# A change to a kernel

A Trainium2 kernel in Tile for eight cores. Each change is traced through the code before it is run; then its result is given, and at the end why.

## The inputs

From the reference program:

~~~python
D_MODEL = 1024
BATCH = 1
SEQ = 2048
DEPTH = 1
GRID_W = 64
D_MIX = D_MODEL
D_ATT = D_MIX // 2
D_HG = D_MIX - D_ATT
ATT_HEADS = 8
ATT_HEAD_DIM = D_ATT // ATT_HEADS
HG_HEADS = 4
HG_HEAD_DIM = D_HG // HG_HEADS
WIN_ROWS_MAX = 8
WIN_COLS = 16
Q_BLOCK_W = 16
K_BLOCK_W = 32
HG_CHUNK = 64
IN_WIDTHS = (D_ATT, D_ATT, D_ATT, D_ATT, D_HG, D_HG, D_HG, D_HG, D_HG)
D_IN = sum(IN_WIDTHS)
LN_EPS = 1e-5
RMS_EPS = 1e-6
DEEPNORM_ALPHA = (2.0 * DEPTH) ** 0.25
DEEPNORM_BETA = (8.0 * DEPTH) ** -0.25
kernel_name = "hymba_natten_hgrn2_deepnorm_encoder"
_first_inputs = setup_float32
_narrow_inputs = setup_float32
~~~

The reference program's inputs, by name, type and shape, before any split over the cores:

~~~text
x: bfloat16 [1, 2048, 1024]
w_in: bfloat16 [1, 1024, 4608]
b_in: bfloat16 [1, 4608]
rpb: bfloat16 [1, 8, 15, 31]
lb_fwd_logits: bfloat16 [2, 512]
lb_bwd_logits: bfloat16 [2, 512]
hg_norm_gain: bfloat16 [1, 512]
w_out: bfloat16 [1, 1024, 1024]
b_out: bfloat16 [1, 1024]
ln_gain: bfloat16 [1, 1024]
ln_bias: bfloat16 [1, 1024]
~~~

## The kernel

This version passes the check below.

~~~python
import ml_dtypes
import numpy as np
import concourse.bass as bass
from concourse import mybir
from concourse.libnrt import PhysicalAddress, get_dma_mask_from_physical, logical_to_physical_core_id
BF = mybir.dt.bfloat16
F32 = mybir.dt.float32
U16 = mybir.dt.uint16
ACT = mybir.ActivationFunctionType
ALU = mybir.AluOpType
ALPHA = 2.0 ** 0.25
RANKS = [list(range(8))]
POOL = [mybir.EngineType.Pool]
SEG = 451
def input_shard_spec():
    return {"x": (None, ("core_a", "core_b", "hbm"), None)}
def physical(arm, r):
    base = arm.logical - arm.logical % 8
    return logical_to_physical_core_id(base + r, arm.node_id_4, trn_type="TRN2")
def send(cc, arm, r, dst, src, sem):
    phys = physical(arm, r)
    pa = PhysicalAddress.from_phys(phys, node_id=arm.node_id_4)
    cc.remote_dma(dst, src, remote_sem=sem, pid=pa.pnc, routing_id=pa.rid,
                  dma_engine_mask=get_dma_mask_from_physical(int(arm) % 128, phys))
def arrivals(arm, senders):
    return sum(get_dma_mask_from_physical(physical(arm, r), int(arm) % 128).bit_count() for r in senders)
def window_table():
    t = np.full((8, 2, 2, 32, 2, 2, 9, 40), 1e30, np.float32)
    for c in range(8):
        halo = [4 * (c - 1 if c else 1) + i for i in range(4)], [4 * (c + 1 if c < 7 else 6) + i for i in range(4)]
        rows = halo[0] + [4 * c + i for i in range(4)] + halo[1]
        for q in range(2):
            for rr in range(2):
                row0 = min(max(4 * c + 2 * q + rr - 4, 0), 24)
                for s in range(9):
                    if not row0 <= rows[2 * q + s] < row0 + 8 or (c in (0, 7) and s == 8):
                        continue
                    for jp in range(2):
                        for cc in range(32):
                            col0 = min(max(32 * jp + cc - 8, 0), 48) - 24 * jp
                            t[c, rr, :, cc, q, jp, s, col0:col0 + 16] = 0.0
    return t.reshape(8, 128, 4 * 9 * 40).astype(ml_dtypes.bfloat16)
def kernel(tc, ins, outs):
    nc = tc.nc
    x, w_in, w_out = ins["x"][0], ins["w_in"][0], ins["w_out"][0]
    out = outs[0][0]
    pid = nc.sync.partition_id()
    pid_g = nc.gpsimd.partition_id()
    nc.scalar.preload_act_table_set("exp_and_others")
    flip = np.zeros((128, 128), ml_dtypes.bfloat16)
    for p in range(128):
        flip[p, p // 32 * 32 + 31 - p % 32] = 1.0
    flip_d = nc.inline_tensor(flip)
    ident_d = nc.inline_tensor(np.eye(128, dtype=ml_dtypes.bfloat16))
    win_d = nc.inline_tensor(window_table())
    s_i, t_i = np.arange(128)[:, None], np.arange(128)[None, :]
    tri_d = nc.inline_tensor(np.stack([s_i <= t_i, s_i >= t_i], 1).astype(np.uint16))
    vd = nc.dram_tensor("vd", [3, 256, 512], BF)
    rpb_d = nc.dram_tensor("rpb_pad", [4096], BF)
    with tc.sbuf_pool(name="sb", bufs=1) as sb, tc.sbuf_pool(name="wp", bufs=4) as wp, \
            tc.sbuf_pool(name="wk", bufs=2) as wk, \
            tc.psum_pool(name="pj", bufs=2) as pj, tc.psum_pool(name="pa", bufs=2) as pa_, \
            tc.psum_pool(name="pm", bufs=2) as pm, tc.psum_pool(name="pb", bufs=1) as pb, tc.manual_schedule():
        V, S, G, T, D = nc.vector, nc.scalar, nc.gpsimd, nc.tensor, nc.sync
        def tile(name, shape, dt=BF, tag=None):
            return sb.tile(shape, dt, name=name, tag=tag or name)
        def collective(outs):
            return tc.collective(replica_groups=RANKS, shared_outs=outs, sems=1, alternate_barrier_sems=True)
        G.dma_start(rpb_d[0:32], ins["rpb"][0].rearrange("a b c -> (a b c)")[0:32])
        G.dma_start(rpb_d[32:3752], ins["rpb"][0].rearrange("a b c -> (a b c)"))
        G.dma_start(rpb_d[3752:3816], ins["rpb"][0].rearrange("a b c -> (a b c)")[0:64])
        xt = tile("xt", [128, 2, 1024])
        ident = tile("ident", [128, 128])
        for i in range(2):
            D.dma_start(xt[:, i], x[i * 128:(i + 1) * 128, :])
        D.dma_start(ident[:], ident_d[:])
        def load_w(i, src=w_in, parts=1):
            w_view = src.rearrange("(k p) c -> p k c", p=128)
            t = wp.tile([128, 8, 512], BF, name="w")
            n = 512 // parts
            for h in range(parts):
                D.dma_start(t[:, :, n * h:n * h + n], w_view[:, :, i * 512 + n * h:i * 512 + n * h + n])
            return t
        w_zf = load_w(5, parts=2)
        prow = tile("prow", [56, 128])
        S.dma_start(prow[0:36], ins["b_in"][0].rearrange("(r f) -> r f", f=128))
        S.dma_start(prow[36:44], ins["lb_fwd_logits"].rearrange("l (r f) -> (l r) f", f=128))
        S.dma_start(prow[44:52], ins["lb_bwd_logits"].rearrange("l (r f) -> (l r) f", f=128))
        S.dma_start(prow[52:56], ins["hg_norm_gain"][0].rearrange("(r f) -> r f", f=128))
        w_zb = load_w(6, parts=2)
        segr = tile("segr", [128, 4, SEG], tag="kbT")
        for hh in range(2):
            for r in range(2):
                src = bass.AP(rpb_d, 32 + hh * 465 + (1 - r) * 31 - 24, [[1, 32], [930, 4], [1, SEG]])
                D.dma_start(segr[r * 64 + hh * 32:r * 64 + hh * 32 + 32], src)
        w_v = load_w(2)
        bv = tile("bv", [128, 2, 512])
        D.dma_start(bv[:, 0], ins["b_in"][0:1, 1024:1536].to_broadcast([128, 512]))
        w_k = load_w(1)
        lnp = tile("lnp", [128, 2, 1024])
        bout = tile("bout", [1, 1024])
        D.dma_start(bout[:], ins["b_out"][0:1, :])
        D.dma_start(bv[:, 1], ins["b_in"][0:1, 3584:4096].to_broadcast([128, 512]))
        flips = tile("flips", [128, 128])
        G.dma_start(flips[:], flip_d[:])
        win = tile("win", [128, 2, 2, 9, 40])
        G.dma_start(win[:].rearrange("p q a b c -> p (q a b c)"), win_d[bass.ds(pid_g, 1)].rearrange("o p f -> (o p) f"))
        tri = tile("tri", [128, 2, 128], U16)
        G.dma_start(tri[:], tri_d[:])
        qz = tile("qz", [128, 4, 2, 4, 2, 32])
        G.memset(qz[:], 0.0)
        am = tile("am", [128, 2, 4, 2, 128])
        G.memset(am[:], 0.0)
        ones = tile("ones", [128, 1024])
        G.memset(ones[:], 1.0)
        mean = tile("mean", [128, 128])
        V.memset(mean[:], 1.0 / 128)
        eps = tile("eps", [128, 2], F32)
        V.memset(eps[:, 0:1], 1e-6)
        V.memset(eps[:, 1:2], 1e-5)
        xT = tile("xT", [128, 8, 256])
        for i in range(2):
            ps = pj.tile([128, 8, 128], BF, name="pj")
            for k in range(8):
                T.transpose(ps[:, k], xt[:, i, k * 128:(k + 1) * 128], ident[:])
            (S.copy if i else V.tensor_copy)(xT[:, :, 128 * i:128 * i + 128], ps[:])
        xs = tile("xs", [128, 2, 1024])
        V.tensor_scalar(xs[:], xt[:], ALPHA, None, ALU.mult)
        pps = pm.tile([128, 56], BF, name="tr", tag="misc")
        T.transpose(pps[:], prow[:], ident[0:56, 0:56])
        par = tile("par", [128, 56], F32)
        V.tensor_copy(par[:], pps[:])
        half = tile("half", [128, 36], F32)
        V.tensor_scalar(half[:], par[:, 0:36], 0.5, None, ALU.mult)
        qbias = tile("qbias", [128, 4], F32)
        V.tensor_scalar(qbias[:], par[:, 0:4], -0.125, None, ALU.mult)
        hgain = tile("hgain", [128, 2, 4], F32)
        V.tensor_scalar(hgain[:, 0], par[:, 52:56], 0.5, None, ALU.mult)
        V.tensor_tensor(hgain[:, 1], hgain[:, 0], par[:, 32:36], ALU.mult)
        lbt = tile("lbt", [128, 2, 4], F32)
        for d in range(2):
            V.tensor_tensor(lbt[:, d], par[:, 36 + 8 * d:40 + 8 * d], par[:, 40 + 8 * d:44 + 8 * d], ALU.subtract)
        S.activation(lbt[:], lbt[:], ACT.Tanh, scale=0.5)
        c0 = tile("c0", [128, 8], F32)
        c1 = tile("c1", [128, 8], F32)
        c1n = tile("c1n", [128, 8], F32)
        lbf = lbt[:].rearrange("p a b -> p (a b)")
        V.tensor_scalar(c0[:], lbf, 0.25, 0.75, ALU.mult, ALU.add)
        V.tensor_scalar(c1[:], lbf, -0.25, 0.25, ALU.mult, ALU.add)
        V.tensor_scalar(c1n[:], lbf, 0.25, -0.25, ALU.mult, ALU.add)
        early = {"n": 0}
        def bank(shape):
            early["n"] += 1
            if early["n"] > 12 or early["n"] % 2 == 0:
                return pj.tile(shape, F32, name="pj")
            return pa_.tile(shape, F32, name="sc")
        def col_pair(w, h, evac, between=None):
            ps = bank([128, 2, 256])
            for c in range(2):
                if c and between:
                    between()
                col = (2 * h + c) * 128
                for k in range(8):
                    T.matmul(ps[:, c], lhsT=w[:, k, col:col + 128], rhs=xT[:, k, :], start=(k == 0), stop=(k == 7))
            for c in range(2):
                evac(2 * h + c, ps[:, c])
        def proj_T(w, evac):
            for h in range(2):
                col_pair(w, h, evac)
        def proj_tok(w, evac):
            for i in range(2):
                ps = bank([128, 512])
                for k in range(8):
                    T.matmul(ps[:], lhsT=xT[:, k, i * 128:(i + 1) * 128], rhs=w[:, k, :], start=(k == 0), stop=(k == 7))
                evac(i, ps[:])
        big0 = tile("big0", [128, 2, 2, 1024], F32)
        th = big0[:, 0].rearrange("p d (h t) -> p d h t", h=4)
        lf = big0[:, 1]
        kk = tile("kk", [128, 2, 4, 256])
        big1 = tile("big1", [128, 2, 2050], F32)
        P = big1[:, 0].rearrange("p (d t) -> p d t", d=2)
        xx = big1[:, 1, 0:2048].rearrange("p (d b t) -> p d b t", d=2, b=16)
        Ep = tile("Ep", [128, 2, 1024])
        Em = tile("Em", [128, 2, 1024])
        dd = tile("dd", [128, 2, 32], F32)
        ee = tile("ee", [128, 2, 32], F32)
        gg = tile("gg", [128, 2, 8], F32)
        Fa = tile("Fa", [128, 2, 8, 2], F32)
        Fb = tile("Fb", [128, 2, 8, 2], F32)
        D2 = tile("D2", [128, 2, 8], F32)
        tot = tile("tot", [128, 8], F32)
        km = kk[:].rearrange("p d h (b t) -> p d (h b) t", b=2)
        kx = Em[:].rearrange("p d (b t) -> p d b t", t=128)
        kb = tile("kb", [128, 2, 8, 128])
        kl = tile("kl", [128, 2, 4, 128], tag="sd")
        def gate_proj(d, w, between=None):
            def evac(p, ps):
                hd = 4 * d + p
                S.activation(th[:, d, p], ps, ACT.Tanh, scale=0.5, bias=half[:, 20 + hd:21 + hd])
                V.tensor_scalar(kk[:, d, p], th[:, d, p], c1n[:, hd:hd + 1], c1[:, hd:hd + 1], ALU.mult, ALU.add)
            col_pair(w, 0, evac)
            if between:
                between()
            col_pair(w, 1, evac)
        def gate_scan(d):
            for p in range(4):
                hd = 4 * d + p
                S.activation(lf[:, d, p * 256:(p + 1) * 256], th[:, d, p], ACT.Ln, scale=c1[:, hd:hd + 1], bias=c0[:, hd:hd + 1])
            V.memset(P[:, d, 0:1], 0.0)
            V.tensor_tensor_scan(P[:, d, 1:1025], ones[:], lf[:, d], 0.0, ALU.mult, ALU.add)
            p32 = P[:, d, 0:1024].rearrange("p (b t) -> p b t", t=32)[:, :, 0]
            p32n = P[:, d, 1:1025].rearrange("p (b t) -> p b t", t=32)[:, :, 31]
            V.tensor_tensor(dd[:, d], p32n, p32, ALU.subtract)
            view = P[:, d, 1:1025] if d == 0 else P[:, d, 0:1024]
            ref = P[:, d, 0:1024].rearrange("p (b t) -> p b t", t=64)[:, :, 32:33].to_broadcast([128, 16, 64])
            V.tensor_tensor(xx[:, d], view.rearrange("p (b t) -> p b t", t=64), ref, ALU.subtract)
        def gate_exp(d):
            xf = xx[:, d].rearrange("p b t -> p (b t)")
            S.activation(Em[:, d], xf, ACT.Exp, scale=-1.0 if d == 0 else 1.0)
            S.activation(ee[:, d], dd[:, d], ACT.Exp)
            S.activation(Ep[:, d], xf, ACT.Exp, scale=1.0 if d == 0 else -1.0)
        def gate_keys(d):
            V.tensor_scalar(Em[:, d], Em[:, d], 1e17, None, ALU.min)
            V.tensor_tensor(kk[:, d].rearrange("p h t -> p (h t)"), kk[:, d].rearrange("p h t -> p (h t)"), Em[:, d], ALU.mult)
            e4 = ee[:, d].rearrange("p (b t) -> p b t", t=4)
            V.tensor_tensor(gg[:, d], e4[:, :, 1], e4[:, :, 2], ALU.mult)
            V.tensor_copy(Fa[:, d, :, 0], e4[:, :, 0])
            V.tensor_tensor(Fa[:, d, :, 1], e4[:, :, 0], gg[:, d], ALU.mult)
            V.tensor_copy(Fb[:, d, :, 1], e4[:, :, 3])
            V.tensor_tensor(Fb[:, d, :, 0], e4[:, :, 3], gg[:, d], ALU.mult)
            V.tensor_tensor(D2[:, d], Fa[:, d, :, 1], e4[:, :, 3], ALU.mult)
            fac = (Fb, Fa)[d][:, d].rearrange("p b c -> p (b c)").unsqueeze(2).to_broadcast([128, 16, 64])
            V.tensor_tensor(kb[:, d].rearrange("p b (c t) -> p (b c) t", c=2), km[:, d].rearrange("p b (c t) -> p (b c) t", c=2), fac, ALU.mult)
            V.tensor_tensor(kl[:, d], kb[:, d].rearrange("p (h b) t -> p h b t", b=2)[:, :, d],
                            D2[:, d].rearrange("p (h b) -> p h b", b=2)[:, :, 1 - d:2 - d].to_broadcast([128, 4, 128]), ALU.mult)
        def gate_late(d):
            near, far = slice(64 - 64 * d, 128 - 64 * d), slice(64 * d, 64 * d + 64)
            V.tensor_copy(kx[:, d, :, near], km[:, d, :, near])
            V.tensor_tensor(kx[:, d, :, far], km[:, d, :, far], gg[:, d].unsqueeze(2).to_broadcast([128, 8, 64]), ALU.mult)
            V.tensor_scalar(Ep[:, d], Ep[:, d], 1e17, None, ALU.min)
        seg = tile("seg", [128, 4, SEG])
        bias = tile("bias", [128, 2, 2, 4, 9, 40])
        def attention_seg(ps_):
            for p in ps_:
                ps = pm.tile([128, SEG], F32, name="flip", tag="misc")
                T.matmul(ps[:], lhsT=flips[:], rhs=segr[:, p], start=True, stop=True)
                V.tensor_copy(seg[:, p], ps[:])
        def attention_bias(eng, pid_e, q):
            first, last = ((8 - pid_e) >> 3) * (8 * 31), ((14 - pid_e) >> 3) * (8 * 31)
            parts = ((0, 4, first), (4, 9, None)) if q == 0 else ((0, 2, first), (2, 6, None), (6, 9, last))
            a = seg[:]
            for jp in range(2):
                for s0, s1, shift in parts:
                    off = a.offset + (s0 + 2) * 31 + 8 - 8 * jp
                    if shift is first:
                        off = off + shift
                    elif shift is last:
                        off = off - 8 * 31 + shift
                    src = bass.AP(a.tensor, off, [list(a.ap[0]), [SEG, 4], [31, s1 - s0], [1, 40]])
                    w = win[:, q, jp, s0:s1].unsqueeze(1).to_broadcast([128, 4, s1 - s0, 40])
                    eng.tensor_tensor(bias[:, q, jp, :, s0:s1], w, src, ALU.subtract)
        gate_proj(0, w_zf)
        w_qa = load_w(0)
        gate_proj(1, w_zb, lambda: attention_seg((0, 1)))
        S.preload_act_table_set("natural_log_exp_and_others")
        attention_seg((2, 3))
        attention_bias(G, pid_g, 0)
        gate_scan(0)
        vn = tile("vn", [128, 2, 512])
        proj_tok(w_v, lambda i, ps: V.tensor_tensor(vn[:, i], ps, bv[:, 0], ALU.add))
        kT = tile("kT", [128, 12, 4, 64])
        kown = kT[:, 4:8]
        halo_k = kT[:, 0:4], kT[:, 8:12]
        halo_v = vd[0], vd[2]
        VJ = tile("VJ", [128, 2, 3, 2, 512])
        w_i = load_w(7)
        D.dma_start(vd[1].rearrange("(t p) f -> p t f", p=128), vn[:])
        def load_v(q):
            for g in range(3):
                for jp in range(2):
                    D.dma_start(VJ[0:120, q, g, jp], bass.AP(vd, ((2 * q + 3 * g) * 64 + 24 * jp) * 512, [[64 * 512, 3], [512, 40], [1, 512]]))
        gate_scan(1)
        w_qh = load_w(4)
        def evac_k(p, ps):
            S.activation(kT[:, 4:8, p, :], ps.rearrange("p (r c) -> p r c", r=4), ACT.Identity, bias=par[:, 4 + p:5 + p])
        col_pair(w_k, 0, evac_k)
        gate_exp(0)
        col_pair(w_k, 1, evac_k)
        with collective([*halo_k, *halo_v]) as cc:
            (sem,) = cc.sems
            for arm in tc.SwitchCoreId(POOL, n=128):
                me = arm.logical % 8
                tos = [(to, side) for to in range(8) for side in range(2)
                       if me == ((to - 1 if to else 1), (to + 1 if to < 7 else 6))[side]]
                for to, side in tos:
                    send(cc, arm, to, halo_k[side], kown, sem)
                for to, side in tos:
                    send(cc, arm, to, halo_v[side], vd[1], sem)
            attention_bias(G, pid_g, 1)
            for arm in tc.SwitchCoreId(POOL, n=128):
                me = arm.logical % 8
                froms = [(me - 1) if me else 1, (me + 1) if me < 7 else 6]
                cc.wait_inc(sem, 2 * arrivals(arm, froms), acquire=[*halo_k, *halo_v])
        gate_exp(1)
        gate_keys(0)
        load_v(0)
        def evac_q(p, ps):
            for hh in range(2):
                sl = slice(hh * 64, hh * 64 + 64)
                S.activation(qz[sl, p, :, :, hh], ps[sl].rearrange("p (r j c) -> p j r c", r=4, j=2), ACT.Identity, scale=-0.125, bias=qbias[sl, p:p + 1])
        proj_T(w_qa, evac_q)
        w_ga = load_w(3)
        load_v(1)
        w_gh = load_w(8)
        gate_keys(1)
        kbT = tile("kbT", [128, 2, 8, 128])
        Ls = tile("Ls", [128, 8, 130])
        def token_major(d):
            ps = pm.tile([128, 4, 2, 128], BF, name="tr", tag="misc")
            for h in range(4):
                for b in range(2):
                    T.transpose(ps[:, h, b], kl[:, d, h] if b == d else kb[:, d, 2 * h + b], ident[:])
            S.copy(kbT[:, d], ps[:].rearrange("p h b t -> p (h b) t"))
        ih = tile("ih", [128, 2, 512])
        def evac_i(i, ps):
            V.tensor_tensor(ih[:, i], ps, bv[:, 1], ALU.add)
            token_major(i)
        proj_tok(w_i, evac_i)
        wo = [load_w(0, w_out)]
        for d in range(2):
            ps = pm.tile([128, 4, 128], F32, name="L", tag="misc")
            for h in range(4):
                for b in range(2):
                    T.matmul(ps[:, h], lhsT=kbT[:, d, 2 * h + b], rhs=ih[:, b, h * 128:(h + 1) * 128], start=(b == 0), stop=(b == 1))
            S.copy(Ls[:, 4 * d:4 * d + 4, 0:128], ps[:])
            d2 = D2[:, d].rearrange("p (b t) -> p b t", t=2)
            V.tensor_tensor(tot[:, 4 * d:4 * d + 4], d2[:, :, 0], d2[:, :, 1], ALU.mult)
        V.tensor_copy(Ls[:, :, 128], tot[:])
        V.tensor_tensor(Ls[:, :, 129], tot[:], Ls[:, :, 128], ALU.subtract)
        RL = tile("RL", [128, 8, 130])
        with collective([RL[:]]) as cc:
            (sem,) = cc.sems
            for arm in tc.SwitchCoreId(POOL, n=128):
                me = arm.logical % 8
                for hd in range(8):
                    send(cc, arm, hd, RL[:, me if hd < 4 else 7 - me], Ls[:, hd], sem)
                cc.wait_inc(sem, arrivals(arm, range(8)), acquire=[RL[:]])
        S.preload_act_table_set("exp_and_others")
        oT = tile("oT", [128, 8, 256])
        sg = tile("sg", [128, 2, 4, 256])
        att = {}
        def block(n):
            return n // 8, n % 8 // 2, n % 2
        def scores(n):
            q, p, jp = block(n)
            sc = pa_.tile([128, 9, 40], F32, name="sc")
            lhsT = qz[:, p, jp, 2 * q:2 * q + 2].rearrange("p r h c -> p (r h c)")
            T.matmul(sc[:], lhsT=lhsT, rhs=kT[:, 2 * q:2 * q + 9, p, 24 * jp:24 * jp + 40], start=True, stop=True)
            s = wk.tile([128, 360], F32, name="s")
            mx = wk.tile([128, 1], F32, name="mx", bufs=3)
            V.tensor_tensor_reduce(s[:], sc[:].rearrange("p a b -> p (a b)"),
                                   bias[:, q, jp, p].rearrange("p a b -> p (a b)"),
                                   1.0, 3e38, ALU.add, ALU.min, mx[:])
            pr = wk.tile([128, 360], BF, name="pr", bufs=4)
            sm = wk.tile([128, 1], F32, name="sm", bufs=3)
            S.activation(pr[:], s[:], ACT.Exp, scale=-1.0, bias=mx[:], accum_out=sm[:])
            att[n] = (pr, sm)
        def scale(n):
            pr, sm = att[n]
            rs = wk.tile([128, 1], F32, name="rs", bufs=3)
            V.reciprocal(rs[:], sm[:])
            dg = wk.tile([128, 128], BF, name="dg", bufs=3)
            V.tensor_scalar(dg[:], ident[:], rs[:], None, ALU.mult)
            att[n] = (pr, dg)
        def flip_p(n):
            pr, dg = att[n]
            pt = pb.tile([128, 3, 128], F32, name="pt")
            for g in range(3):
                T.matmul(pt[0:120, g], lhsT=pr[:, g * 120:(g + 1) * 120], rhs=dg[:], start=True, stop=True)
            pts = wk.tile([128, 3, 128], BF, name="pts")
            S.copy(pts[0:120], pt[0:120])
            att[n] = pts
        def values(n):
            q, p, jp = block(n)
            pts = att.pop(n)
            if n % 4 == 0:
                att["pv"] = pb.tile([128, 2, 2, 2, 2, 32], F32, name="pv")
            elif n == 14:
                att["pv"] = pa_.tile([128, 2, 2, 2, 2, 32], F32, name="pv", tag="sc")
            pv = att["pv"]
            for g in range(3):
                T.matmul(pv[:, p % 2, :, :, jp].rearrange("p h r c -> p r h c"), lhsT=VJ[0:120, q, g, jp, p * 128:(p + 1) * 128],
                         rhs=pts[0:120, g].rearrange("p (r h c) -> p r h c", h=2, r=2), start=(g == 0), stop=(g == 2))
            if n % 4 == 3 or n == 13:
                t = slice(128 * q, 128 * q + 128)
                ps = slice(p - 1, p + 1) if n < 12 else slice(p, p + 1)
                for hh in range(2):
                    sl = slice(hh * 64, hh * 64 + 64)
                    V.tensor_tensor(oT[sl, ps, t], pv[sl, ps.start % 2:ps.start % 2 + ps.stop - ps.start, hh].rearrange("p a r j c -> p a (r j c)"), sg[sl, 0, ps, t], ALU.mult)
        qh = tile("qh", [128, 4, 256])
        qm = Ep[:].rearrange("p d (b t) -> p d b t", t=128)
        qb = tile("qb", [128, 2, 8, 128])
        aoff = tile("aoff", [128, 4, 2, 128], tag="vn")
        sd = tile("sd", [128, 8, 128])
        def evac_qh(p, ps):
            S.activation(qh[:, p], ps, ACT.Identity, bias=par[:, 16 + p:17 + p])
        def queries(d):
            V.tensor_tensor(Ep[:, d], qh[:].rearrange("p h t -> p (h t)"), Ep[:, d], ALU.mult)
        def block_queries(d):
            fac = (Fa, Fb)[d][:, d].rearrange("p b c -> p (b c)").unsqueeze(2).to_broadcast([128, 16, 64])
            G.tensor_tensor(qb[:, d].rearrange("p b (c t) -> p (b c) t", c=2), qm[:, d].rearrange("p b (c t) -> p (b c) t", c=2), fac, ALU.mult)
        def near_scores(d, hp):
            ps = pm.tile([128, 4, 128], F32, name="A", tag="misc")
            for b in range(4):
                for c in range(2):
                    t = slice(64 * c, 64 * c + 64)
                    T.matmul(ps[:, b, t], lhsT=(km if c == d else kx)[:, d, 4 * hp + b], rhs=qm[:, d, 4 * hp + b, t], start=True, stop=True)
            V.copy_predicated(am[:, d, 2 * hp:2 * hp + 2].rearrange("p a b c -> p (a b) c"), tri[:, d:d + 1].to_broadcast([128, 4, 128]), ps[:])
        def far_scores(hp):
            ps = pm.tile([128, 2, 2, 128], F32, name="A", tag="misc")
            for h2 in range(2):
                h = 2 * hp + h2
                for d in range(2):
                    T.matmul(ps[:, h2, d], lhsT=kb[:, d, 2 * h + d], rhs=qb[:, d, 2 * h + 1 - d], start=True, stop=True)
            S.copy(aoff[:, 2 * hp:2 * hp + 2], ps[:])
        def scaled_states(d):
            for h in range(4):
                V.tensor_scalar(sd[:, 4 * d + h], SI[:, 4 * d + h], D2[:, d, 2 * h + d:2 * h + d + 1], None, ALU.mult)
        po = {}
        def recur_out(b):
            po[b] = pj.tile([128, 4, 128], F32, name="pj")
            for h in range(4):
                e = slice(h * 128, h * 128 + 128)
                o = po[b][:, h]
                T.matmul(o, lhsT=ih[:, b, e], rhs=am[:, 0, h, b], start=True, stop=False)
                T.matmul(o, lhsT=ih[:, b, e], rhs=am[:, 1, h, b], start=False, stop=False)
                T.matmul(o, lhsT=ih[:, 1 - b, e], rhs=aoff[:, h, 1 - b], start=False, stop=False)
                for d in range(2):
                    st = SI if b == d else sd
                    T.matmul(o, lhsT=st[:, 4 * d + h], rhs=qb[:, d, 2 * h + b], start=False, stop=(d == 1))
        rms, og = {}, {}
        def norm_square(b):
            rms[b] = wk.tile([128, 512], BF, name="sq")
            S.activation(rms[b][:], po[b][:].rearrange("p a b -> p (a b)"), ACT.Square)
            og[b] = wk.tile([128, 512], F32, name="og")
            V.tensor_tensor(og[b][:].rearrange("p (h t) -> p h t", h=4), po[b][:], sg[:, 1, :, b * 128:b * 128 + 128], ALU.mult)
        def norm_mean(b):
            ms = pj.tile([128, 512], F32, name="pj")
            T.matmul(ms[:], lhsT=mean[:], rhs=rms[b][:], start=True, stop=True)
            rs = wk.tile([128, 512], F32, name="ln")
            S.activation(rs[:], ms[:], ACT.Ln, bias=eps[:, 0:1])
            S.activation(rs[:], rs[:], ACT.Exp, scale=-0.5)
            V.tensor_tensor(oT[:, 4:8, b * 128:b * 128 + 128], og[b][:].rearrange("p (h t) -> p h t", h=4), rs[:].rearrange("p (h t) -> p h t", h=4), ALU.mult)
        def evac_g(path, row):
            def evac(p, ps):
                t = wk.tile([128, 512], F32, name="og")[:, 0:256]
                hb = wk.tile([128, 512], BF, name="sq")[:, 0:256]
                S.activation(t, ps, ACT.Tanh, scale=0.5, bias=half[:, row + p:row + p + 1])
                if path:
                    S.activation(hb, ps, ACT.Identity, scale=hgain[:, 0, p:p + 1], bias=hgain[:, 1, p:p + 1])
                else:
                    S.activation(hb, ps, ACT.Identity, scale=0.5, bias=half[:, row + p:row + p + 1])
                V.scalar_tensor_tensor(sg[:, path, p], t, 1.0, hb, ALU.add, ALU.mult)
            return evac
        wo.append(load_w(1, w_out))
        for i, nme in enumerate(("ln_gain", "ln_bias")):
            D.dma_start(lnp[:, i], ins[nme][0:1, :].to_broadcast([128, 1024]))
        ST = tile("ST", [128, 8, 128], F32)
        STb = tile("STb", [128, 8, 128])
        dec = tile("dec", [128, 8], F32)
        SI = tile("SI", [128, 8, 128])
        def incoming_states():
            G.memset(ST[:, 0], 0.0)
            G.tensor_tensor(dec[:], RL[:, :, 128], RL[:, :, 129], ALU.add)
            for i in range(7):
                G.tensor_tensor(ST[:, i + 1], ST[:, i], dec[:, i:i + 1].to_broadcast([128, 128]), ALU.mult)
                G.tensor_tensor(ST[:, i + 1], ST[:, i + 1], RL[:, i, 0:128], ALU.add)
        def exchange_states():
            S.copy(STb[:], ST[:])
            with collective([SI[:]]) as cc:
                (sem,) = cc.sems
                for arm in tc.SwitchCoreId(POOL, n=128):
                    me = arm.logical % 8
                    for r in range(8):
                        send(cc, arm, r, SI[:, me], STb[:, r if me < 4 else 7 - r], sem)
                block_queries(0)
                block_queries(1)
                for arm in tc.SwitchCoreId(POOL, n=128):
                    cc.wait_inc(sem, arrivals(arm, range(8)), acquire=[SI[:]])
        held = {}
        def columns(w, p, evac):
            h, c = divmod(p, 2)
            if "late" in held:
                held.pop("late")()
            if c == 0:
                held["ps"] = pj.tile([128, 2, 256], F32, name="pj")
            ps = held["ps"]
            for k in range(8):
                T.matmul(ps[:, c], lhsT=w[:, k, p * 128:p * 128 + 128], rhs=xT[:, k, :], start=(k == 0), stop=(k == 7))
            if c:
                evac(2 * h, ps[:, 0])
                held["late"] = lambda: evac(2 * h + 1, ps[:, 1])
        y = {}
        recv = [tile(f"recv{i}", [128, 8, 1024], tag=f"big{i}") for i in range(2)]
        out_v = out.rearrange("(r i p) c -> r i p c", i=2, p=128)
        def project(i, ks, hfs=(0, 1)):
            last = 3 if i else 7
            for hf in hfs:
                if (i, hf) not in y:
                    y[i, hf] = pj.tile([128, 512], F32, name="pj") if i else pm.tile([128, 512], F32, name="y", tag="misc")
                    T.matmul(y[i, hf][:], lhsT=ident[:], rhs=xs[:, i, hf * 512:hf * 512 + 512], start=True, stop=False)
                    T.matmul(y[i, hf][:], lhsT=ones[0:1, 0:128], rhs=bout[:, hf * 512:hf * 512 + 512], start=False, stop=False)
                for k in ks:
                    T.matmul(y[i, hf][:], lhsT=oT[:, k, i * 128:(i + 1) * 128], rhs=wo[hf][:, k], start=False, stop=(k == last))
        ln = {}
        def ln_stats(i):
            st = wk.tile([128, 2, 6], F32, name="st")
            for hf in range(2):
                V.bn_stats(st[:, hf], y[i, hf][:])
            mv = wk.tile([128, 2], F32, name="mv")
            V.bn_aggr(mv[:], st[:].rearrange("p a b -> p (a b)"))
            rstd = wk.tile([128, 1], F32, name="rstd")
            S.activation(rstd[:], mv[:, 1:2], ACT.Ln, bias=eps[:, 1:2])
            S.activation(rstd[:], rstd[:], ACT.Exp, scale=-0.5)
            ln[i] = (mv, rstd)
        def ln_affine(eng, i, n_, c):
            eng.tensor_tensor(n_, n_, lnp[:, 0, c], ALU.mult)
            eng.tensor_tensor(recv[i][:, 0, c], n_, lnp[:, 1, c], ALU.add)
        def ln_first():
            mv, rstd = ln[0]
            nb = wk.tile([128, 1], F32, name="nb")
            V.scalar_tensor_tensor(nb[:], mv[:, 0:1], -1.0, rstd[:], ALU.mult, ALU.mult)
            n_ = wk.tile([128, 1024], BF, name="n")
            for hf in range(2):
                c = slice(512 * hf, 512 * hf + 512)
                S.activation(n_[:, c], y[0, hf][:], ACT.Identity, scale=rstd[:], bias=nb[:])
                ln_affine(V, 0, n_[:, c], c)
        def ln_last():
            mv, rstd = ln[1]
            n_ = wk.tile([128, 1024], BF, name="n")
            nf = wk.tile([128, 512], F32, name="ln")
            quarters = [slice(256 * qt, 256 * qt + 256) for qt in range(4)]
            V.scalar_tensor_tensor(nf[:, quarters[0]], y[1, 1][:, quarters[0]], mv[:, 0:1], lnp[:, 0, quarters[2]], ALU.subtract, ALU.mult)
            nb = wk.tile([128, 1], F32, name="nb")
            V.scalar_tensor_tensor(nb[:], mv[:, 0:1], -1.0, rstd[:], ALU.mult, ALU.mult)
            for qt in range(2):
                S.activation(n_[:, quarters[qt]], y[1, 0][:, quarters[qt]], ACT.Identity, scale=rstd[:], bias=nb[:])
            for qt in range(2):
                c, g = quarters[qt], quarters[2 + qt]
                if qt:
                    V.scalar_tensor_tensor(nf[:, c], y[1, 1][:, c], mv[:, 0:1], lnp[:, 0, g], ALU.subtract, ALU.mult)
                V.scalar_tensor_tensor(recv[1][:, 0, g], nf[:, c], rstd[:], lnp[:, 1, g], ALU.mult, ALU.add)
            for qt in range(2):
                ln_affine(V, 1, n_[:, quarters[qt]], quarters[qt])
        evac_ga, evac_gh = evac_g(0, 12), evac_g(1, 32)
        cols = [(w_qh, evac_qh), (w_ga, evac_ga), (w_gh, evac_gh)]
        cols = [lambda w=w, p=p, e=e: columns(w, p, e) for w, e in cols for p in range(4)]
        extra = {n: [] for n in range(19)}
        for n in range(8):
            extra[n] += [cols.pop(0) for _ in range(1 + n % 2)]
        extra[0].append(lambda: gate_late(0))
        extra[1].append(lambda: gate_late(1))
        extra[2].append(incoming_states)
        extra[3] += [lambda: queries(0), lambda: queries(1)]
        extra[4] += [exchange_states, lambda: near_scores(0, 0)]
        extra[5] += [lambda: near_scores(0, 1)]
        extra[6] += [lambda: near_scores(1, 0), lambda: far_scores(0)]
        extra[7] += [lambda: near_scores(1, 1), lambda: far_scores(1), lambda: held.pop("late")(),
                     lambda: S.preload_act_table_set("natural_log_exp_and_others"), lambda: scaled_states(0), lambda: scaled_states(1)]
        extra[8] += [lambda: recur_out(0), lambda: norm_square(0)]
        extra[9] += [lambda: project(0, [0, 1]), lambda: norm_mean(0)]
        extra[10] += [lambda: recur_out(1), lambda: norm_square(1), lambda: project(0, [4, 5])]
        extra[11] += [lambda: project(0, [6, 2]), lambda: norm_mean(1)]
        extra[12] += [lambda: project(0, [3, 7]), lambda: ln_stats(0)]
        extra[13] += [lambda: project(1, [4, 5]), ln_first]
        extra[14] += [lambda: project(1, [6, 7])]
        extra[16] += [lambda: project(1, [0])]
        extra[17] += [lambda: project(1, [1])]
        extra[18] += [lambda: project(1, [2])]
        flips_at = {n + 3 if n < 13 else 16 if n < 15 else 17: [] for n in range(16)}
        values_at = {n: [] for n in range(19)}
        for n in range(16):
            flips_at[n + 3 if n < 13 else 16 if n < 15 else 17].append(n)
            values_at[n + 4 if n < 13 else 17 if n < 15 else 18].append(n)
        for n in range(19):
            for m in flips_at.get(n, []):
                flip_p(m)
            if n < 16:
                scores(n)
            if 0 <= n - 1 < 16:
                scale(n - 1)
            for m in values_at[n]:
                values(m)
            for f in extra[n]:
                f()
        project(1, [3])
        ln_stats(1)
        ln_last()
        pieces = [(0, slice(0, 512)), (0, slice(512, 1024))] + [(1, slice(256 * qt, 256 * qt + 256)) for qt in (2, 3, 0, 1)]
        with tc.collective(replica_groups=RANKS, shared_outs=[recv[i][:, 1:8] for i in range(2)], sems=6, alternate_barrier_sems=True) as cc:
            for arm in tc.SwitchCoreId(POOL, n=128):
                me = arm.logical % 8
                if me != 0:
                    for sem, (i, c) in zip(cc.sems, pieces):
                        send(cc, arm, 0, recv[i][:, me, c], recv[i][:, 0, c], sem)
                else:
                    cc.wait_entry_barrier(synchronizes=[recv[i][:, 1:8] for i in range(2)])
                    for sem, (i, c) in zip(cc.sems, pieces):
                        cc.wait_inc(sem, arrivals(arm, range(1, 8)), acquire=[recv[i][:, 1:8, c]])
        with tc.If(pid == 0):
            for i, c in pieces:
                D.dma_start(out=out_v[:, i, :, c].rearrange("r p c -> p r c"), in_=recv[i][:, :, c])
~~~

## The check

Each version is built for the chip and then run in the instruction-level simulator with its race detector on. The run must end, and the outputs must be finite and agree with the reference within bounds. A version can fail by a data race, a semaphore race, a deadlock, NaN or inf, wrong values, a read of memory that it has not written, or a refusal by the build. The simulator fills memory that was never written with NaN and refuses most reads of bytes that still belong to an earlier tile. Tile gives a tile its slot at its first write; tiles of one tag take their slots in the order in which the code first writes them, while other ready work may be reordered; a deadlock over slots is found when the kernel is built.

## Change 1, to the kernel above

~~~diff
--- before.py
+++ after.py
@@ -74,12 +74,12 @@
         for i in range(2):
             D.dma_start(xt[:, i], x[i * 128:(i + 1) * 128, :])
         D.dma_start(ident[:], ident_d[:])
-        def load_w(i, src=w_in, parts=1):
+        def load_w(i, src=w_in, parts=1, eng=D):
             w_view = src.rearrange("(k p) c -> p k c", p=128)
             t = wp.tile([128, 8, 512], BF, name="w")
             n = 512 // parts
             for h in range(parts):
-                D.dma_start(t[:, :, n * h:n * h + n], w_view[:, :, i * 512 + n * h:i * 512 + n * h + n])
+                eng.dma_start(t[:, :, n * h:n * h + n], w_view[:, :, i * 512 + n * h:i * 512 + n * h + n])
             return t
         w_zf = load_w(5, parts=2)
         prow = tile("prow", [56, 128])
@@ -296,6 +296,7 @@
                     send(cc, arm, to, halo_k[side], kown, sem)
                 for to, side in tos:
                     send(cc, arm, to, halo_v[side], vd[1], sem)
+            w_ga = load_w(3, eng=G)
             attention_bias(G, pid_g, 1)
             for arm in tc.SwitchCoreId(POOL, n=128):
                 me = arm.logical % 8
@@ -309,9 +310,7 @@
                 sl = slice(hh * 64, hh * 64 + 64)
                 S.activation(qz[sl, p, :, :, hh], ps[sl].rearrange("p (r j c) -> p j r c", r=4, j=2), ACT.Identity, scale=-0.125, bias=qbias[sl, p:p + 1])
         proj_T(w_qa, evac_q)
-        w_ga = load_w(3)
         load_v(1)
-        w_gh = load_w(8)
         gate_keys(1)
         kbT = tile("kbT", [128, 2, 8, 128])
         Ls = tile("Ls", [128, 8, 130])
@@ -326,7 +325,6 @@
             V.tensor_tensor(ih[:, i], ps, bv[:, 1], ALU.add)
             token_major(i)
         proj_tok(w_i, evac_i)
-        wo = [load_w(0, w_out)]
         for d in range(2):
             ps = pm.tile([128, 4, 128], F32, name="L", tag="misc")
             for h in range(4):
@@ -344,6 +342,8 @@
                 me = arm.logical % 8
                 for hd in range(8):
                     send(cc, arm, hd, RL[:, me if hd < 4 else 7 - me], Ls[:, hd], sem)
+            w_gh = load_w(8, eng=G)
+            for arm in tc.SwitchCoreId(POOL, n=128):
                 cc.wait_inc(sem, arrivals(arm, range(8)), acquire=[RL[:]])
         S.preload_act_table_set("exp_and_others")
         oT = tile("oT", [128, 8, 256])
@@ -462,19 +462,17 @@
                     S.activation(hb, ps, ACT.Identity, scale=0.5, bias=half[:, row + p:row + p + 1])
                 V.scalar_tensor_tensor(sg[:, path, p], t, 1.0, hb, ALU.add, ALU.mult)
             return evac
-        wo.append(load_w(1, w_out))
-        for i, nme in enumerate(("ln_gain", "ln_bias")):
-            D.dma_start(lnp[:, i], ins[nme][0:1, :].to_broadcast([128, 1024]))
+        wo = []
         ST = tile("ST", [128, 8, 128], F32)
         STb = tile("STb", [128, 8, 128])
         dec = tile("dec", [128, 8], F32)
         SI = tile("SI", [128, 8, 128])
-        def incoming_states():
-            G.memset(ST[:, 0], 0.0)
-            G.tensor_tensor(dec[:], RL[:, :, 128], RL[:, :, 129], ALU.add)
-            for i in range(7):
-                G.tensor_tensor(ST[:, i + 1], ST[:, i], dec[:, i:i + 1].to_broadcast([128, 128]), ALU.mult)
-                G.tensor_tensor(ST[:, i + 1], ST[:, i + 1], RL[:, i, 0:128], ALU.add)
+        def incoming_states(steps):
+            if 0 in steps:
+                V.memset(ST[:, 0], 0.0)
+                V.tensor_tensor(dec[:], RL[:, :, 128], RL[:, :, 129], ALU.add)
+            for i in steps:
+                V.scalar_tensor_tensor(ST[:, i + 1], ST[:, i], dec[:, i:i + 1], RL[:, i, 0:128], ALU.mult, ALU.add)
         def exchange_states():
             S.copy(STb[:], ST[:])
             with collective([SI[:]]) as cc:
@@ -483,8 +481,10 @@
                     me = arm.logical % 8
                     for r in range(8):
                         send(cc, arm, r, SI[:, me], STb[:, r if me < 4 else 7 - r], sem)
-                block_queries(0)
-                block_queries(1)
+                for i in range(2):
+                    wo.append(load_w(i, w_out, eng=G))
+                for i, nme in enumerate(("ln_gain", "ln_bias")):
+                    G.dma_start(lnp[:, i], ins[nme][0:1, :].to_broadcast([128, 1024]))
                 for arm in tc.SwitchCoreId(POOL, n=128):
                     cc.wait_inc(sem, arrivals(arm, range(8)), acquire=[SI[:]])
         held = {}
@@ -504,14 +504,13 @@
         recv = [tile(f"recv{i}", [128, 8, 1024], tag=f"big{i}") for i in range(2)]
         out_v = out.rearrange("(r i p) c -> r i p c", i=2, p=128)
         def project(i, ks, hfs=(0, 1)):
-            last = 3 if i else 7
             for hf in hfs:
                 if (i, hf) not in y:
                     y[i, hf] = pj.tile([128, 512], F32, name="pj") if i else pm.tile([128, 512], F32, name="y", tag="misc")
                     T.matmul(y[i, hf][:], lhsT=ident[:], rhs=xs[:, i, hf * 512:hf * 512 + 512], start=True, stop=False)
                     T.matmul(y[i, hf][:], lhsT=ones[0:1, 0:128], rhs=bout[:, hf * 512:hf * 512 + 512], start=False, stop=False)
                 for k in ks:
-                    T.matmul(y[i, hf][:], lhsT=oT[:, k, i * 128:(i + 1) * 128], rhs=wo[hf][:, k], start=False, stop=(k == last))
+                    T.matmul(y[i, hf][:], lhsT=oT[:, k, i * 128:(i + 1) * 128], rhs=wo[hf][:, k], start=False, stop=(k == 3))
         ln = {}
         def ln_stats(i):
             st = wk.tile([128, 2, 6], F32, name="st")
@@ -560,20 +559,21 @@
             extra[n] += [cols.pop(0) for _ in range(1 + n % 2)]
         extra[0].append(lambda: gate_late(0))
         extra[1].append(lambda: gate_late(1))
-        extra[2].append(incoming_states)
-        extra[3] += [lambda: queries(0), lambda: queries(1)]
-        extra[4] += [exchange_states, lambda: near_scores(0, 0)]
-        extra[5] += [lambda: near_scores(0, 1)]
-        extra[6] += [lambda: near_scores(1, 0), lambda: far_scores(0)]
-        extra[7] += [lambda: near_scores(1, 1), lambda: far_scores(1), lambda: held.pop("late")(),
-                     lambda: S.preload_act_table_set("natural_log_exp_and_others"), lambda: scaled_states(0), lambda: scaled_states(1)]
-        extra[8] += [lambda: recur_out(0), lambda: norm_square(0)]
-        extra[9] += [lambda: project(0, [0, 1]), lambda: norm_mean(0)]
-        extra[10] += [lambda: recur_out(1), lambda: norm_square(1), lambda: project(0, [4, 5])]
-        extra[11] += [lambda: project(0, [6, 2]), lambda: norm_mean(1)]
-        extra[12] += [lambda: project(0, [3, 7]), lambda: ln_stats(0)]
-        extra[13] += [lambda: project(1, [4, 5]), ln_first]
-        extra[14] += [lambda: project(1, [6, 7])]
+        extra[2] += [lambda: incoming_states(range(0, 2)), lambda: queries(0)]
+        extra[3] += [lambda: incoming_states(range(2, 5)), lambda: queries(1), lambda: block_queries(0), lambda: block_queries(1)]
+        extra[4] += [lambda: incoming_states(range(5, 7)), exchange_states, lambda: near_scores(0, 0)]
+        extra[5] += [lambda: near_scores(0, 1), lambda: near_scores(1, 0)]
+        extra[6] += [lambda: near_scores(1, 1), lambda: far_scores(0)]
+        extra[7] += [lambda: far_scores(1), lambda: held.pop("late")(),
+                     lambda: S.preload_act_table_set("natural_log_exp_and_others"), lambda: scaled_states(1)]
+        extra[8] += [lambda: recur_out(0), lambda: norm_square(0), lambda: scaled_states(0)]
+        extra[9] += [lambda: project(0, [0]), lambda: norm_mean(0)]
+        extra[10] += [lambda: recur_out(1), lambda: norm_square(1), lambda: project(0, [1])]
+        extra[11] += [lambda: project(0, [4, 5]), lambda: norm_mean(1)]
+        extra[12] += [lambda: project(0, [6, 7, 2, 3]), lambda: ln_stats(0)]
+        extra[13] += [lambda: project(1, [4])]
+        extra[14] += [ln_first, lambda: project(1, [5, 6])]
+        extra[15] += [lambda: project(1, [7])]
         extra[16] += [lambda: project(1, [0])]
         extra[17] += [lambda: project(1, [1])]
         extra[18] += [lambda: project(1, [2])]
~~~

### Trace

**1. The hunks, in order.**
- `load_w` gains `eng=D`, which chooses the DMA queue for a tile of tag `w` (`wp`, bufs=4).
- `w_ga = load_w(3, eng=G)` moves into the halo collective, after the sends.
- The old `w_ga`, `w_gh` and first `wo` loads go from the sync queue.
- `w_gh` moves into the `RL` collective, whose core switch splits into a sending and a waiting one.
- `wo = []` replaces the append, and the `lnp` loads leave the sync queue.
- `incoming_states(steps)` moves to V as `scalar_tensor_tensor`, touching `ST`, `dec`, `RL`.
- `exchange_states` loses the two `block_queries` and gains the two `wo` loads and the `lnp` loads on G.
- `project` stops at `k == 3` for both halves.
- The `extra` lists are rearranged: `queries(0)` goes from round 3 to 2, `block_queries` to round 3, and the scores, states, projections and `ln_first` move.

**2. Weight slots.** The order of first writes is zf, zb, v, k, qa, i, qh, ga, gh, wo0, wo1. With four slots, ga takes k's, gh takes qa's, wo0 takes i's and wo1 takes qh's. The last k reader is `col_pair(w_k, 1, evac_k)`, before the halo collective. The qa reader `proj_T(w_qa, evac_q)` and the i reader `proj_tok(w_i, evac_i)` stand before the `RL` collective. The qh columns run in rounds 0 to 2, while wo1 is loaded in round 4. No load waits on a reader that the code places behind it.

**3. Queue and operands of the moved loads.** Plain DMAs from the GpSimd queue are legal; the Trainium skill ties only transposes to the hardware descriptor path. Each `w` load has 128 × 8 runs of 1 KiB, with shapes unchanged. `lnp` has no reader before `ln_first` in round 14.

**4. Split switch in `RL`.** The second loop uses only `arrivals(arm, range(8))`, so it needs no `me`. Semaphore `sem` still gets the same sends and the same wait. `acquire=[RL[:]]` still names the bytes that V later reads, so the new reader engine has a declared producer.

**5. State recurrence.** Steps are 0,1 in round 2, then 2,3,4 in round 3, then 5,6 in round 4. Trip 0 memsets `ST[:, 0]`, forms `dec`, and writes `ST[:, 1]`. Step 3 writes `ST[:, 4]` from `ST[:, 3]`; step 6 writes `ST[:, 7]`. `dec[:, i:i + 1]` is a [128,1] fp32 scalar, legal for V, and all inputs start at partition 0. `S.copy(STb[:], ST[:])` follows in round 4 with all eight rows written.

**6. Does the earlier `queries(0)` find all of `qh`?** It reads `qh[:].rearrange("p h t -> p (h t)")`, i.e. four rows of 256. Those come from `evac_qh` through `columns`, which defers: `held["late"] = lambda: evac(2 * h + 1, ps[:, 1])`, run by the next `columns` call. Column counts come from `range(1 + n % 2)`, so rounds 0 to 3 have 1, 2, 1, 2.
- Round 0, p=0: matmuls only.
- Round 1, p=1: row 0 is evacuated and row 1 is deferred. Then p=2 begins with `held.pop("late")()`, writing row 1.
- Round 2, p=3: nothing is pending at entry; matmuls run, row 2 is evacuated, and row 3 is deferred.
- Still round 2: `extra[2] += [lambda: incoming_states(range(0, 2)), lambda: queries(0)]` runs.
- Round 3: the first `w_ga` column pops the deferred call and only then writes `qh[:, 3]`.

So at `queries(0)` row 3 has no write before it in the code.

**7. Could something else close it?** `qh = tile("qh", [128, 4, 256])` has its own tag in the bufs=1 pool, and no memset touches it. The only writer is `S.activation(qh[:, p], ...)`. Dependencies follow the order in which the code issues accesses, so the later write of row 3 is ordered after this read, not before it. Before the change both queries stood in `extra[3]`, after that round's columns had popped row 3. `queries(1)` still stands there and is sound. The suspicion holds for d=0, elements 768 to 1023 of each partition.

**8. Consequence.** The multiply overwrites `Ep[:, 0, 768:1024]` with products of never-written bytes, which are NaN in the simulator. `block_queries(0)` copies them into `qb`, head 3, and `near_scores(0, 1)` reads them through `qm`. They then reach `recur_out`, `norm_mean` and the output if execution continues.

**9. Remaining order of recurrence work.** `block_queries` in round 3 follows both queries. `near_scores(1, 0)` in round 5 follows `gate_late(1)` in round 1, and `far_scores` reads `qb` from round 6 on. `recur_out(0)` needs `sd` for d=1, written by `scaled_states(1)` in round 7; `recur_out(1)` in round 10 needs d=0, written in round 8. These are in order.

**10. Projections and PSUM slots.** Half 0 takes k as 0,1,4,5,6,7,2,3 and half 1 as 4,5,6,7,0,1,2,3; each ends at 3, so `stop` is right. Values 7 write `oT` rows 2,3 in round 11, before their use in round 12. `project(1, [4])` in round 13 first takes both `pj` slots, after `norm_mean(1)` in round 11. The two `y[0, hf]` take the `misc` slots in round 9, after the last `far_scores` in round 7. `ln_first` in round 14 frees nothing that half 1 needs. `wo` holds two entries from round 4, before round 9.

**11. Weighing.** The loads, collectives, recurrence and projections close. One fault is certain: `queries(0)` in round 2 reads `qh[:, 3]` before its deferred evacuation in round 3, on every core and every schedule that keeps the code's dependencies. The first thing met is the read of unwritten memory; NaN is its result further on. The forecast is a failure by that read, with NaN as the other name under which it could surface.

Verdict before the run: it reads memory that it has not written, or goes out of bounds (chance of passing: 4 in 100).

### Result

The version read memory that it had not written, or went out of bounds.

~~~text
concourse.bass_interp.WorkerFailure: Worker process crashed during simulation: 1 (exit code 1), 2 (exit code 1), 3 (exit code 1), 4 (exit code 1), 5 (exit code 1), 6 (exit code 1), 7 (exit code 1)
Worker 1 raised RuntimeError: Attempt to read data for sbuf tensor qh_2385 (id: 65) accessed memory that's partially uninitialized
(The other workers' errors are in this exception's `raised`, and on stderr.)
~~~

## Trying a fix

Step 6 of the trace found this fault. The message's "sbuf tensor qh_2385 (id: 65)" is `qh`, and "partially uninitialized" is its row 3, which `queries(0)` reads in round 2. The repair has to run the deferred `evac_qh` for p=3 first. Calling `held.pop("late")()` there keeps the earlier query.

~~~diff
--- before.py
+++ after.py
@@ -560,5 +560,5 @@
         extra[0].append(lambda: gate_late(0))
         extra[1].append(lambda: gate_late(1))
-        extra[2] += [lambda: incoming_states(range(0, 2)), lambda: queries(0)]
+        extra[2] += [lambda: incoming_states(range(0, 2)), lambda: held.pop("late")(), lambda: queries(0)]
         extra[3] += [lambda: incoming_states(range(2, 5)), lambda: queries(1), lambda: block_queries(0), lambda: block_queries(1)]
         extra[4] += [lambda: incoming_states(range(5, 7)), exchange_states, lambda: near_scores(0, 0)]
~~~

Round 2 issues column p=3 first, so "late" is present and holds row 3; after the pop all four rows precede `queries(0)`. Round 3 tests `"late" in held`, finds nothing, and takes a new `pj` tile, so no row is evacuated twice and no slot order changes. The `sg` rows are flushed before their readers. The remaining risk is a fault the first one hid, chiefly in the weight loads moved to the GpSimd queue inside the collectives. Chance of passing: 82 in 100.

The patched version passed the check.

The run confirms that with `held.pop("late")()` ahead of `queries(0)` the whole change passes in the simulator; the patched version was not run on a chip. This cures the fault, since the write of row 3 now precedes its read. It gives up only the deferral of that evacuation into round 3. Running `queries(0)` in `extra[3]`, before `block_queries(0)`, would also serve, at the price of the earlier query. The moved loads passed with the rest, not alone.

## Why change 1 failed

The deciding rule is in the code's order: Tile's dependencies follow the accesses as issued, so a write issued later cannot feed an earlier read. Before the change, both queries stood behind round 3's columns, whose first call ran the pending evacuation. A chip would be harmed too (not run): V would multiply whatever bytes lay in `qh[:, 3]` into `Ep[:, 0, 768:1024]`.

The trace in hindsight. The forecast was right. Steps 6 and 7 decided it and hold: the first by running the columns round by round against the deferred evacuation, the second by excluding any other writer of `qh`. The phrase of step 10, "`ln_first` in round 14 frees nothing that half 1 needs", holds too: `ln_first` ends the reads of `y[0, hf]` in the `misc` slots, while half 1 takes its tiles from `pj`. The message settles step 8's doubt: the read itself stops the run before any NaN result is reported. The pass of the patched version supports the closings of steps 2 to 5, 9 and 10 in the simulator.

To carry over. When a consumer is moved earlier in a hand-made schedule whose producer defers a write through a held callback, list which rows have been written at the place where the consumer is issued, not which matmuls have been issued.
